# A change to a kernel

A Trainium2 kernel in raw Bass. Each change is traced through the code before it is run; then its result is given, and at the end why.

## The inputs

From the reference program:

~~~python
D_MODEL = 1024
BATCH = 1
SEQ = 1024
DEPTH = 1
DEC_BATCH = 8
DEC_SEQ = 4
PAST_LEN = 8192
PAGE_SIZE = 128
HEAD_DIM = 64
N_HEADS = 8
D_ATTN = N_HEADS * HEAD_DIM
D_CONV = D_MODEL - D_ATTN
CONV_WIDTH = 3
WINDOWS = (128, 512, 2048)
DILATIONS = (1, 4, 16)
MAX_WINDOW = max(WINDOWS)
Q_BLOCK = 128
D_IN = 3 * D_ATTN + 3 * D_CONV
D_FF = -(-8 * D_MODEL // (3 * 256)) * 256
RMS_EPS = 1e-6
ATTN_SCALE = HEAD_DIM ** -0.5
NEG_INF = -1e30
kernel_name = "hymba_longnet_shortconv_step"
_drawn_inputs = setup_inputs
def setup_inputs(seed: int = 0) -> dict:
    key = jax.random.key(seed)
    ks = jax.random.split(key, 16)
    f32 = jnp.float32
    n_buf = min(MAX_WINDOW, PAST_LEN)
    def nrm(k, shape, scale):
        return jax.random.normal(k, shape, f32) * scale
    return {
        'x_prompt': nrm(ks[0], (BATCH, SEQ, D_MODEL), 1.0),
        'x_sample': nrm(ks[1], (DEC_BATCH, DEC_SEQ, D_MODEL), 1.0),
        'state_attn_k': nrm(ks[2], (DEPTH, DEC_BATCH, n_buf, N_HEADS, HEAD_DIM), 1.0),
        'state_attn_v': nrm(ks[3], (DEPTH, DEC_BATCH, n_buf, N_HEADS, HEAD_DIM), 1.0),
        'state_conv': nrm(ks[4], (DEPTH, DEC_BATCH, CONV_WIDTH - 1, D_CONV), 1.0),
        'norm_mix_g': 1.0 + nrm(ks[5], (DEPTH, D_MODEL), 0.01),
        'w_in': nrm(ks[6], (DEPTH, D_MODEL, D_IN), D_MODEL ** -0.5),
        'w_conv': nrm(ks[7], (DEPTH, CONV_WIDTH, D_CONV), CONV_WIDTH ** -0.5),
        'w_out': nrm(ks[8], (DEPTH, D_ATTN + D_CONV, D_MODEL), (D_ATTN + D_CONV) ** -0.5),
        'norm_ffn_g': 1.0 + nrm(ks[9], (DEPTH, D_MODEL), 0.01),
        'w_gate': nrm(ks[10], (DEPTH, D_MODEL, D_FF), D_MODEL ** -0.5),
        'w_up': nrm(ks[11], (DEPTH, D_MODEL, D_FF), D_MODEL ** -0.5),
        'w_down': nrm(ks[12], (DEPTH, D_FF, D_MODEL), D_FF ** -0.5),
        'norm_final_g': 1.0 + nrm(ks[13], (D_MODEL,), 0.01),
    }
def setup_inputs(seed=0):
    import zlib
    import numpy as np
    out = dict(_drawn_inputs(seed))
    spreads = {}
    factors = {'norm_mix_g': 3.827,
     'norm_ffn_g': 39.864,
     'norm_final_g': 30.028,
     'state_attn_k': 2.942,
     'state_attn_v': 3.572}
    for name, (base, spread) in spreads.items():
        noise = np.random.default_rng([zlib.crc32(name.encode()), seed]).standard_normal(out[name].shape)
        drawn = base * np.exp(spread * noise) if base else spread * noise
        out[name] = __import__('jax').numpy.asarray(drawn.astype(out[name].dtype))
    for name, factor in factors.items():
        out[name] = (out[name] * factor).astype(out[name].dtype)
    return out
~~~

## The kernel

This version passes the check below. Parts that the changes do not touch are left out, as marked.

~~~python
from contextlib import ExitStack
import numpy as np
import concourse.bass as bass
from concourse import mybir
F32 = mybir.dt.float32
F32R = mybir.dt.float32r
I32 = mybir.dt.int32
I16 = mybir.dt.int16
ALU = mybir.AluOpType
ACT = mybir.ActivationFunctionType
AX = mybir.AxisListType
P = 128
# ... lines 13 to 28 left out
HK = FT // 2
# ... lines 30 to 37 left out
QK_UNITS, V_UNITS, CONV_UNITS, OUT_UNITS = 8, 4, 12, 8
CONV0 = QK_UNITS + V_UNITS
OUT0 = CONV0 + CONV_UNITS
FFN0 = OUT0 + OUT_UNITS
# ... lines 42 to 45 left out
PAIR_FIRST, PAIR_END = 4, 20
PAIRS = list(range(PAIR_FIRST, PAIR_END, 2))
# ... lines 48 to 54 left out
def build(nc, xT, w, gains, taps, conv_state, state_k, state_v, yT, kT, v_out, conv_tail):
    with ExitStack() as ctx:
# ... lines 57 to 128 left out
        MOVING = {"P1": A11, "P2": A12, "P3": S4, "P4": A22, "P5": S1, "P6": S2, "P7": S3}
# ... lines 130 to 228 left out
        t_d = nc.dram_tensor("t_d", [HK, P, 2048], F32).ap()
# ... lines 230 to 239 left out
        sums_copied, sums_added, scratch_out = sem("sums_copied"), sem("sums_added"), sem("scratch_out")
# ... lines 241 to 286 left out
        def cols(c):
            return slice(CH * c, CH * (c + 1))
        def half(h):
            return slice(HT * h, HT * (h + 1))
        def quarter(c):
            return slice(QC * c, QC * (c + 1))
        def two_banks(b):
            return ps[:, b:b + 2, 0:QC]
        def slots(pos, n=1):
            return slice(512 * (pos % SLOTS), 512 * (pos % SLOTS) + 512 * n)
# ... lines 297 to 306 left out
        def half_unit(f, product):
# ... lines 308 to 314 left out
            return {"P1": g[:, 0:512], "P2": g[:, 512:1024], "P6": second_t, "P7": u[:, 0:512], "P5": first_t,
                    "P4": g[:, 512:1024], "P3": u[:, 512:1024]}[product]
        def half_slots(f, product):
            if product == "A4":
                at = slots(POS[f, product]).start
                return slice(at, at + 256)
            return slots(POS[f, product], 1 if f else 2)
        def free_slots(eng, pos, n):
            for before in range(pos - SLOTS, pos - SLOTS + n):
                if before < 0:
                    eng.wait_ge(job_done, jobs_through(FFN0 - RING + (before + SLOTS) // 2))
                elif before in SUB_AT:
# ... lines 327 to 363 left out
        def down_blocks(x, y):
            return w[DOWN0 + HK * x:DOWN0 + HK * x + HK].rearrange("k p n -> p k n")[:, :, 512 * y:512 * y + 512]
        def sums_blocks(product):
            return t_d.rearrange("k p n -> p k n")[:, :, 512 * W_SUMS[product]:512 * W_SUMS[product] + 512]
        def out_half(product, m):
            n, h = {"P1": (m, 0), "P2": (m, 0), "P6": (m, 1), "P4": (m, 1), "P5": (m + 4, 1), "P7": (m + 4, 1),
                    "P3": (m + 4, 0)}[product]
# ... lines 371 to 382 left out
        def _(sp):
# ... lines 384 to 415 left out
            def store_parts(j):
                n, c = QK_ORDER[j]
                tk = slice(CH * c, min(CH * c + CH, PROMPT))
                m = tk.stop - tk.start
                sp.wait_ge(row_lo_made, j + 1)
                for x, part in enumerate((row_hi, row_lo)):
                    sp.dma_start(qk_d[n, x, :, tk], f32(part[j % OUT_RING][:, 0:m])).then_inc(rows_stored[j % OUT_RING], 16)
# ... lines 423 to 438 left out
            for i in range(V_JOBS):
# ... lines 440 to 444 left out
                if i == 1:
                    unit(CONV0 + 2)
# ... lines 447 to 472 left out
                    load_values(7)
                    load_values(8)
                    load_values(9)
                if n == 6:
                    load_values(10)
                    load_values(11)
                    load_values(12)
                if n == 7:
                    load_values(13)
            unit(25)
            def load_part(place_, unit_, second, arrived):
                at = 512 if second else 0
                sp.dma_start(f32(place_), qk_d[unit_, :, :, at:at + 512].rearrange("x p t -> p x t")).then_inc(arrived, 16)
            def load_queries(g):
                if g:
                    sp.wait_ge(scored, KT * (g - 1) + 4)
                load_part(st_q[0], g, False, q_first_in)
            def load_keys_first(g):
                if g >= 2:
                    sp.wait_ge(scored, KT * (g - 1))
                load_part(st_k[g % 2], 4 + g, False, k_first_in[g % 2])
            def load_second(g):
                if g:
                    sp.wait_ge(scored, KT * g if g > 1 else 5)
                load_part(st_q[1] if g else q_begin, g, True, second_in)
                load_part(k_second if g else k_begin, 4 + g, True, second_in)
            def load_pair_values(g):
                if g >= 2:
                    sp.wait_ge(pv_done, 4 * (g - 1))
                sp.dma_start(st_v[g % 2], v_out[0:PROMPT, P * g:P * g + P].rearrange("(k p) n -> p k n", p=P)
                             ).then_inc(v_in[g % 2], 16)
            for s in range(OUT_RING):
                sp.wait_ge(rows_stored[s], 16 * ROWS_STORED[s])
            sp.wait_ge(s_scored, 8)
            sp.wait_ge(s_biased, 2)
            load_queries(0)
            load_keys_first(0)
            sp.wait_ge(job_done, jobs_through(OUT0 - RING))
            load_second(0)
            load_pair_values(0)
            sp.wait_ge(job_done, IN_JOBS)
            load_keys_first(1)
            load_queries(1)
            load_pair_values(1)
            load_second(1)
            load_keys_first(2)
            unit(26)
            load_pair_values(2)
            load_queries(2)
            load_second(2)
            load_keys_first(3)
            unit(27)
            load_pair_values(3)
# ... lines 526 to 534 stand in the diff
            for k in range(KT):
                sp.dma_start(res[:, k, :], xT[:, k, :]).then_inc(x_in[k], 16)
            for u in range(OUT0 + 3 + STAGE, FFN0):
                unit(u)
            sp.wait_ge(y_out, 16)
            def load_raw(what, f):
                at, no = RAW_AT[what, f], RAW_NO[what, f]
                if no == 1 and at < STAGE:
                    sp.wait_ge(w_split, 2 * (FFN0 - STAGE + at) + 2)
                elif no > 1:
                    was, g = RAW_LOADS[at][no - 2]
                    for key in raw_used(was, g):
                        split_ready(sp, key)
                sp.dma_start(raws[at], w[FFN0 + LOAD[what, f]]).then_inc(raw_in[at], 16)
            def store_hidden(h, f):
                sp.wait_ge((hidden1, hidden2)[h], f + 1)
                if f >= 2:
                    sp.wait_ge(h_out[h][f % 2], 16 * (f // 2))
                sp.dma_start(h_d[h, :, f, :].rearrange("p (x t) -> p x t", x=2), b2_of(f) if h else b1[f % 2]
                             ).then_inc(h_out[h][f % 2], 16)
            def put_away(k):
                sp.dma_start(res_d[:, k, :], res[:, k, :]).then_inc(scratch_out, 16)
            def load_hidden(name, piece):
                i, j = int(name[1]) - 1, int(name[2]) - 1
                k, n = 4 * piece, 3 if piece == 2 else 4
                f = HK * j + k
                sp.dma_start(place(HOME[name][k], n).rearrange("p (k t) -> p k t", k=n),
                             h_d[i, :, f:f + n, :]).then_inc(part_in_a[name][piece], 16)
            def load_down(n):
                s = STEP_ORDER[n]
                i, k = divmod(s, HK)
                if n >= DOWN_RAWS:
                    low_ready(sp, STEP_ORDER[n - DOWN_RAWS], 0)
                product = DOWN_PRODUCTS[i]
                if product in W_PLAIN:
                    x, y = W_PLAIN[product]
                    source = w[DOWN0 + HK * x + k][:, 512 * y:512 * y + 512]
                else:
                    source = t_d[k][:, 512 * W_SUMS[product]:512 * W_SUMS[product] + 512]
                sp.dma_start(down_words(s), source).then_inc(down_in[n % DOWN_RAWS], 16)
            for f in range(2):
                load_raw("gate", f)
                load_raw("up", f)
            load_raw("gate", 2)
            store_hidden(0, 0)
            store_hidden(1, 0)
            sp.wait_ge(y_done, 2 * KT)
            put_away(0)
            put_away(1)
            load_raw("up", 2)
            load_raw("gate", 3)
            store_hidden(1, 1)
            put_away(2)
            put_away(3)
            load_raw("up", 3)
            put_away(4)
            put_away(5)
            store_hidden(0, 1)
            load_raw("gate", 4)
            put_away(6)
            put_away(7)
            store_hidden(0, 2)
            store_hidden(1, 2)
            load_raw("up", 4)
            sp.wait_ge(scratch_out, 16 * KT)
            load_raw("gate", 5)
            load_raw("up", 5)
            for a in PAIRS:
                n = a + 2
                store_hidden(0, a - 1)
                store_hidden(1, a - 1)
                load_raw(*(("gate", n) if n < PAIR_END else ("up", n)))
                load_raw(*(("up", n) if n < PAIR_END else ("gate", n)))
                if n < PAIR_END:
                    load_raw("gate", n + 1)
# ... lines 610 to 615 stand in the diff
            sp.wait_ge(sub_done, SUBS * len(PAIRS))
            split_ready(sp, (PAIR_END - 1, "P3"))
            for k in range(KT):
# ... lines 619 to 625 stand in the diff
            load_down(1)
            sp.wait_ge(gate_done, GATE_NO[FT - 1, "P1"])
            load_hidden("a11", 0)
            split_ready(sp, (FT - 1, "P5"))
            load_down(2)
            split_ready(sp, (FT - 1, "P6"))
            sp.wait_ge(t_made, T_BASE[FT - 1] + 4)
            load_down(3)
            split_ready(sp, (FT - 1, "P4"))
            load_down(4)
            load_down(5)
            split_ready(sp, (FT - 1, "P3"))
            load_down(6)
            load_down(7)
            load_hidden("a22", 0)
            sp.wait_ge(gate_done, GATE_NO[FT - 1, "P2"])
            load_hidden("a11", 1)
            sp.wait_ge(gate_done, GATE_NO[FT - 1, "P6"])
            load_hidden("a21", 0)
            load_hidden("a22", 1)
            load_hidden("a21", 1)
            sp.wait_ge(gate_done, GATE_NO[FT - 1, "P5"])
            load_hidden("a11", 2)
            load_hidden("a21", 2)
            for s in range(DOWN_RAWS, DOWN_RAWS + 4):
                load_down(s)
            store_hidden(0, FT - 1)
            store_hidden(1, FT - 1)
            sp.wait_ge(h_out[1][1], 16 * HK)
            load_hidden("a22", 2)
            for s in range(DOWN_RAWS + 4, DOWN_RAWS + 10):
                load_down(s)
            sp.wait_ge(h_out[0][1], 16 * HK)
            for piece in range(3):
                load_hidden("a12", piece)
            for s in range(DOWN_RAWS + 10, DOWN_STEPS):
                load_down(s)
# ... lines 663 to 671 left out
        def _(pool):
# ... lines 673 to 677 left out
            def split(u, slot, stage, arrived, released, hi=None, lo=None):
                pool.wait_ge(w_in[stage], arrived)
                if u == OUT0:
# ... lines 681 to 686 left out
                pool.wait_ge(w_split, 2 * u + 1)
                pool.tensor_tensor(lo, w_stage[:, stage, :], f32(hi), ALU.subtract).then_inc(w_split, 1)
            def straight(u):
                if QK_UNITS < u < CONV0:
                    split(u, None, u % STAGE, 16 * (u // STAGE + 1), None, v_hi[u - QK_UNITS], v_lo[u - QK_UNITS])
                    return
                before = u - 2 * RING if CONV0 <= u < CONV0 + 2 else u - RING
                if u == CONV0 + 2:
                    before = QK_UNITS
                if u in (OUT0 + 3, OUT0 + 4):
                    split(u, None, u % STAGE, 16 * (u // STAGE + 1), None, *late_units[u - OUT0 - 3])
                    return
                if u >= OUT0 + 5:
                    split(u, u - OUT0 - 5, u % STAGE, 16 * (u // STAGE + 1), jobs_through(u - 5))
                    return
                split(u, u % RING, u % STAGE, 16 * (u // STAGE + 1), jobs_through(before) if u >= RING else None)
            pool.wait_ge(part_in, 16)
            pool.tensor_copy(w_hi[:, 0, 0:256], w_stage[:, 0, 0:256]).then_inc(part_split, 1)
            pool.wait_ge(part_split, 1)
            pool.tensor_tensor(w_lo[:, 0, 0:256], w_stage[:, 0, 0:256], f32(w_hi[:, 0, 0:256]), ALU.subtract
                               ).then_inc(part_split, 1)
            pool.wait_ge(w_in[0], 16)
            pool.tensor_copy(w_hi[:, 0, 256:1024], w_stage[:, 0, 256:1024]).then_inc(w_split, 1)
            pool.wait_ge(w_split, 1)
            pool.tensor_tensor(w_lo[:, 0, 256:1024], w_stage[:, 0, 256:1024], f32(w_hi[:, 0, 256:1024]), ALU.subtract
                               ).then_inc(w_split, 1)
            pool.iota(row_i[:, 0:1], pattern=[[0, 1]], base=0, channel_multiplier=1)
            pool.iota(col_i[:, :], pattern=[[1, 16]], base=0, channel_multiplier=0)
            pool.iota(head_i, pattern=[[1, HEADS], [0, HD]], base=0, channel_multiplier=0)
            pool.iota(own_i[:, :, :], pattern=[[16, 2], [-1, SAMP]], base=0, channel_multiplier=0)
            pool.iota(key_i[:, 0:KEYS - PAST + FAR], pattern=[[-16, FAR // 16], [-1, NT]], base=PAST, channel_multiplier=0)
            pool.iota(key_i[:, KEYS - PAST + FAR:], pattern=[[-1, PAST - FAR]], base=PAST - FAR, channel_multiplier=0)
            pool.iota(age_i[:, :], pattern=[[-1, 1024]], base=896, channel_multiplier=1).then_inc(made, 1)
            pool.memset(q_blk[:, :, :, :], 0.0).then_inc(q_zeroed, 1)
            pool.wait_ge(sq_added, KT - 1)
            straight(2)
            def conv_low(p):
# ... lines 724 to 740 stand in the diff
                    pool.wait_ge(s_scored, 8)
                if t >= 4:
                    pool.wait_ge(turned, SUMS_FILL[(t - 4) // 2] + 1)
                x = 2 * (t % 4)
                pool.tensor_copy(recip[t % 4].rearrange("p (h d) -> p h d", h=2),
                                 row_rec[:, x:x + 2].unsqueeze(2).broadcast_to([P, 2, HD])).then_inc(spread, 1)
            def mixed_parts(u):
                g, q = u // 4, 256 * (u % 4)
                pool.wait_ge(mixed, u + 1)
                pool.tensor_copy(act_hi[:, g, q:q + 256], o_mixed[u % 2]).then_inc(mix_hi, 1)
                pool.wait_ge(mix_hi, u + 1)
                pool.tensor_tensor(act_lo[:, g, q:q + 256], o_mixed[u % 2], f32(act_hi[:, g, q:q + 256]),
                                   ALU.subtract).then_inc(mix_lo, 1)
            for g in range(STEPS // KT):
                b = KT * g
                spread_reciprocals(b)
                if g:
                    mixed_parts(4 * g - 2)
                spread_reciprocals(b + 1)
                if g:
                    straight(OUT0 + g - 1)
                spread_reciprocals(b + 2)
                spread_reciprocals(b + 3)
                if g:
                    mixed_parts(4 * g - 1)
                else:
                    conv_low(3)
                spread_reciprocals(b + 4)
                spread_reciprocals(b + 5)
                mixed_parts(4 * g)
                mixed_parts(4 * g + 1)
                spread_reciprocals(b + 6)
# ... lines 773 to 778 stand in the diff
                pool.tensor_tensor(w_lo_row[:, cols_], half_unit(f, product), f32(w_hi_row[:, cols_]), ALU.subtract
                                   ).then_inc(half_split, 1)
            def down_lows(s):
                for x, (source, (hi, lo)) in enumerate(((down_words(s), down_weights(s)), (down_source(s), down_moving(s)))):
                    pool.wait_ge(down_high, 2 * AT[s] + x + 1)
                    pool.tensor_tensor(lo, source, f32(hi), ALU.subtract).then_inc(pool_low, 1)
            def weight_sums(f):
                g, u = raw("gate", f), raw("up", f)
                raw_ready(pool, "gate", f)
                raw_ready(pool, "up", f)
                if f == PAIR_END:
                    split_ready(pool, (f - 2, "P5"))
                    pool.wait_ge(t_made, T_BASE[f])
                elif f > 1:
                    split_ready(pool, (f - 1, "P5"))
                    split_ready(pool, (f - 1, "P6"))
                    pool.wait_ge(t_made, T_BASE[f])
                pool.tensor_tensor(t1, u[:, 0:512], g[:, 0:512], ALU.subtract).then_inc(t_made, 1)
                pool.wait_ge(t_made, T_BASE[f] + 1)
                pool.tensor_tensor(t2, u[:, 512:1024], t1, ALU.subtract).then_inc(t_made, 1)
                pool.tensor_tensor(u[:, 0:512], u[:, 512:1024], u[:, 0:512], ALU.subtract).then_inc(t_made, 1)
            def last_weight_sum(f):
                g = raw("gate", f)
                split_ready(pool, (f, "P2"))
                pool.wait_ge(t_made, T_BASE[f] + 3)
                pool.tensor_tensor(g[:, 512:1024], g[:, 512:1024], t2, ALU.subtract).then_inc(t_made, 1)
            def second_hidden(f):
                pool.wait_ge(silu2, f + 1)
                pool.wait_ge(up2, f)
                pool.tensor_tensor(b2_of(f), b2_of(f), b3_of(f), ALU.mult).then_inc(hidden2, 1)
            def third_sum(f):
                u = raw("up", f)
                pool.wait_ge(pair_sum, pair_sums(f, "t", 0))
                pool.tensor_tensor(u[:, 0:512], u[:, 512:1024], u[:, 0:512], ALU.subtract).then_inc(t_made, 1)
            def fourth_sum_of(f):
                g = raw("gate", f)
                split_ready(pool, (f - f % 2, "A4" if f % 2 else "A1"))
                pool.wait_ge(pair_sum, pair_sums(f, "t", 1) if f % 2 else pair_sums(f, "blocks", 3))
                pool.tensor_tensor(g[:, 512:1024], g[:, 512:1024], weight_t(f)[1], ALU.subtract).then_inc(t_made, 1)
            def pair_ahead(a):
                weight_low(a, "P1")
                weight_low(a + 1, "P1")
                weight_low(a, "A1")
                second_hidden(a - 2) if a > PAIR_FIRST else second_hidden(a - 1)
                third_sum(a)
                weight_low(a, "P6")
                weight_low(a, "A2")
                if a > PAIR_FIRST:
                    second_hidden(a - 1)
                third_sum(a + 1)
                weight_low(a + 1, "P6")
# ... lines 830 to 844 stand in the diff
            weight_low(1, "P1")
            weight_low(1, "P2")
            last_weight_sum(1)
            weight_low(1, "P7")
            weight_low(2, "P1")
            weight_low(1, "P4")
            weight_low(1, "P6")
            weight_low(1, "P3")
            second_hidden(1)
            last_weight_sum(2)
            weight_low(2, "P5")
            weight_low(2, "P4")
            weight_low(2, "P3")
            weight_low(3, "P1")
            weight_sums(3)
            weight_low(3, "P2")
            last_weight_sum(3)
            for product in ("P6", "P7", "P5"):
                weight_low(3, product)
            second_hidden(2)
            weight_low(3, "P4")
            weight_low(3, "P3")
            pair_ahead(PAIR_FIRST)
# ... lines 868 to 873 stand in the diff
                weight_low(a, "P5")
                weight_low(a, "P4")
                weight_low(a, "P3")
                for product in ("P7", "P5", "P4", "P3"):
                    weight_low(a + 1, product)
                if a + 2 < PAIR_END:
                    pair_ahead(a + 2)
            f = PAIR_END
            weight_low(f, "P1")
            weight_sums(f)
            weight_low(f, "P2")
            last_weight_sum(f)
            second_hidden(f - 2)
            weight_low(f, "P6")
            weight_low(f, "P7")
            second_hidden(f - 1)
            weight_low(f, "P5")
            weight_low(f, "P4")
            weight_low(f, "P3")
            weight_low(f + 1, "P1")
            weight_sums(f + 1)
            weight_low(f + 1, "P2")
            last_weight_sum(f + 1)
            for product in ("P6", "P7", "P5"):
                weight_low(f + 1, product)
            second_hidden(f)
            weight_low(f + 1, "P4")
            weight_low(f + 1, "P3")
            for step in range(POOL_STEPS - 1):
                down_lows(step)
            second_hidden(f + 1)
            down_lows(POOL_STEPS - 1)
            pool.wait_ge(last_sq, 16)
            for k in range(4, KT):
                pool.tensor_scalar(res[:, k, quarter(3)], res[:, k, quarter(3)], g_sb[:, 2, k:k + 1], None, ALU.mult
                                   ).then_inc(pool_done, 1)
            pool.wait_ge(row_moved, 1)
            for k in (6, 7):
                pool.wait_ge(pool_done, k - 3)
                pool.tensor_tensor(y_last[:, k, :], res[:, k, quarter(3)], sq_part[0], ALU.mult).then_inc(pool_done, 1)
        @block.tensor
        def _(pe):
            def unit_ready(u):
                pe.wait_ge(w_split, 2 * u + 2)
            def three_pass(out, unit_slot, k, wcols, rhs_hi, rhs_lo, first, last):
# ... lines 919 to 922 left out
            def tile_job(bank, c, slot):
                for k in range(KT):
                    mm = three_pass(ps[:, bank, 0:CH], slot, k, slice(P * k, P * k + P),
# ... lines 926 to 929 left out
            for k in range(KT):
# ... lines 931 to 933 left out
                for c in range(NC):
                    mm = three_pass(ps[:, IN_BANK + c, 0:CH], 0, k, slice(P * k, P * k + P),
# ... lines 936 to 996 left out
            def own_values():
                pe.wait_ge(own_copied, 2)
                for k in range(KT):
                    u, wc = k // 2, slice(512 * (k % 2), 512 * (k % 2) + 512)
# ... lines 1001 to 1003 left out
            for tt in range(VT - 1):
                tk = slice(P * tt, P * tt + P)
# ... lines 1006 to 1009 left out
                for k in range(KT):
# ... lines 1011 to 1013 left out
                    wc = slice(512 * (k % 2), 512 * (k % 2) + 512)
# ... lines 1015 to 1023 left out
            def scores(t):
# ... lines 1025 to 1037 left out
                for x, half in enumerate(sorted(score_halves(t))):
                    width = max(256, min(n - 512 * x, 512))
                    keys = (k_second if g else k_begin) if x else st_k[g % 2]
                    for y, z in ((0, 0), (0, 1), (1, 0)):
                        for h in range(2):
                            r = slice(HD * h, HD * h + HD)
# ... lines 1044 to 1069 left out
            def values(u):
# ... lines 1071 to 1078 left out
                for k in range(i + 1):
                    at = P if k == i else 0
                    for h in range(2):
                        r = slice(HD * h, HD * h + HD)
# ... lines 1083 to 1085 left out
            def out_job(j):
                n, c = OUT_ORDER[j]
                unit_ready(OUT0 + n)
# ... lines 1089 to 1098 left out
                for i, k in enumerate((4, 5, 6, 7, 0, 1, 2, 3)):
# ... lines 1100 to 1102 left out
                    wk, tk = slice(P * k, P * k + P), quarter(c)
# ... lines 1104 to 1118 left out
            def last_conv_part(x):
                for k in (2 * x, 2 * x + 1):
                    mm = three_pass(ps[:, conv_bank(CONV_JOBS - 1), 0:CH], (CONV_UNITS - 1) % RING, k,
                                    slice(P * k, P * k + P), act_hi[:, k, cols(NC - 1)], act_lo[:, k, cols(NC - 1)],
# ... lines 1123 to 1125 left out
            for cj in range(CONV_JOBS - 1):
                n, c = divmod(cj, NC)
                if c == 0:
                    unit_ready(CONV0 + n)
# ... lines 1130 to 1249 left out
            def plain_job(product):
# ... lines 1251 to 1254 left out
                elif product == "U1":
                    pe.wait_ge(h_done, OUT_JOBS)
                elif product == "G2":
# ... lines 1258 to 1263 left out
                for x in range(2):
                    out, tk = ps[:, bank + x, 0:QC], slice(QC * x, QC * x + QC)
                    for k in range(KT):
# ... lines 1267 to 1273 left out
                        wk = slice(P * k, P * k + P)
# ... lines 1275 to 1278 left out
            def gate_job(f, product):
                bank = {"P2": 4, "P4": 0, "P7": 0}.get(product, 6 if f % 2 else 2)
                split_ready(pe, (f, product))
                if product == "P1":
                    if f == 1:
                        pe.wait_ge(silu1, 1)
                    elif f == 2:
# ... lines 1286 to 1288 left out
                elif product == "P2":
# ... lines 1290 to 1292 left out
                    elif f == PAIR_END:
# ... lines 1294 to 1296 left out
                elif product == "P7":
# ... lines 1298 to 1301 left out
                elif product == "P6":
                    pe.wait_ge(p1_kept, f)
                elif product == "P5":
                    pe.wait_ge(u2_kept, f)
                elif product == "P3":
                    pe.wait_ge(up2, f)
                elif product == "P4":
# ... lines 1309 to 1313 left out
                for x in range(2):
                    out, tk = ps[:, bank + x, 0:QC], slice(QC * x, QC * x + QC)
                    for k in range(4):
                        if f == 1 and x == 0 and product in FIRST_LOWS:
                            pe.wait_ge(dve_lo, FIRST_LOWS[product] + k + 1)
                        wk = slice(P * k, P * k + P)
# ... lines 1320 to 1323 left out
            def sub_jobs(a, name):
                split_ready(pe, (a, name))
                at = half_slots(a, name).start
                for i, p in enumerate(SUB_SLOTS[name[1]]):
# ... lines 1328 to 1330 left out
                    else:
                        pe.wait_ge(gate1, PAIR_FIRST - 1)
                    if a == PAIR_FIRST and p in BLOCK_LOWS:
# ... lines 1334 to 1337 left out
                    for k in range(2):
                        wk = slice(at + 256 * i + P * k, at + 256 * i + P * k + P)
# ... lines 1340 to 1344 left out
            def bank_free(i, m):
                if i:
                    pe.wait_ge(down_put, TILES[i] - 4 + m + 1)
                elif m == 0:
                    pe.wait_ge(gate2, FT - 1)
                elif m == 1:
                    pe.wait_ge(hidden1, FT - 1)
                elif m == 2:
# ... lines 1353 to 1357 left out
            def down_tile(s, m, x):
# ... lines 1359 to 1361 left out
                out, wk, tk = ps[:, 2 * m + x, 0:QC], slice(P * m, P * m + P), slice(QC * x, QC * x + QC)
# ... lines 1363 to 1390 left out
            for what in ORDER:
                if what[0] == 0:
                    plain_job(what[1])
                elif what[1][0] == "A":
# ... lines 1395 to 1431 left out
        def _(act):
# ... lines 1433 to 1462 left out
            act.wait_ge(raw_lo, KT)
            copy(x_own[:, :, SAMP:2 * SAMP], act_lo[:, :, PROMPT:TOK]).then_inc(own_copied, 1)
            act.wait_ge(col_put, VT)
            for j in range(QK_JOBS, QK_JOBS + V_JOBS):
                if j == QK_JOBS + V_JOBS - 2:
                    act.wait_ge(job_done, QK_JOBS + V_JOBS)
                    copy(v_low, ps[SAMP:2 * SAMP, OWN_BANK, :]).then_inc(own_copied, 1)
                    act.wait_ge(v_summed, 1)
                act.wait_ge(job_done, j + 1)
                act.wait_ge(rows_stored[j % OUT_RING], 16 * rows_stored_by(j - OUT_RING))
                if j - OUT_RING < QK_JOBS:
                    act.wait_ge(kept, kept_through(j - OUT_RING))
                i = j - QK_JOBS
                tt, vb = divmod(i, 2)
                m = P if tt < VT - 1 else SAMP
                r = r_col[0:m, tt:tt + 1]
                src = ps[0:m, IN_BANK + tt % 6, 256 * vb:256 * vb + 256]
                if tt == VT - 1:
                    src = v_low[:, 256 * vb:256 * vb + 256]
                    act.activation(v_s[:, 256 * vb:256 * vb + 256], src, ACT.Copy, scale=r).then_inc(own_copied, 1)
                act.activation(out32[0:m, j % OUT_RING, 0:256], src, ACT.Copy, scale=r).then_inc(val_copied, 1)
            def sample_exp(b):
                act.wait_ge(s_biased, b + 1)
                act.activation(s_row, s_row, ACT.Exp, scale=-1.0, bias=s_neg[:, b:b + 1],
                               accum_out=s_sum[:, b:b + 1]).then_inc(s_exped, 1)
            def sample_turned(b):
                act.wait_ge(s_turned, b + 1)
                if b:
                    act.wait_ge(s_pv, KBLK)
                copy(s_turn[:, 0:4, :], ps[:, 0, :].rearrange("p (i r) -> p i r", i=4)).then_inc(s_copied, 1)
                copy(s_turn[:, 4:7, :], ps[:, 1, 0:384].rearrange("p (i r) -> p i r", i=3)).then_inc(s_copied, 1)
                copy(s_turn[0:SAMP, 7, :], ps[0:SAMP, 1, 384:512]).then_inc(s_copied, 1)
            def conv_high(p):
                if p == 1:
                    for j in range(QK_JOBS - OUT_RING, QK_JOBS):
                        act.wait_ge(rows_stored[j % OUT_RING], 16 * rows_stored_by(j))
                act.wait_ge(b_used, NC * p + NC)
# ... lines 1500 to 1507 stand in the diff
            conv_high(1)
            conv_high(2)
            def exponential(t, h):
                x = 2 * (t % 4) + h
                act.wait_ge(biased, 2 * t + h + 1)
                act.activation(prow(t, h), prow(t, h), ACT.Exp, scale=-1.0, bias=row_neg[:, x:x + 1],
                               accum_out=row_sum[:, x:x + 1]).then_inc(exped, 1)
            def turned_copies(t):
                for f in STEP_FILLS[t]:
                    if copies(f)[0] == 0:
                        act.wait_ge(turned, f + 1)
                        if t >= 4:
                            act.wait_ge(pv_done, t // 2 - 1)
                        if t % KT == 1:
                            copy(*first_tile(f))
                        copy(*fill_tiles(f)).then_inc(act_copied, 1)
            def sums_copy(u):
                act.wait_ge(turned, SUMS_FILL[u] + 1)
                if u >= 2:
                    act.wait_ge(mix_lo, u - 1)
                copy(*fill_tiles(SUMS_FILL[u])).then_inc(act_copied, 1)
            def exponentials(t):
                exponential(t, 0)
                exponential(t, 1)
            for g in range(STEPS // KT):
                b = KT * g
                if g:
                    sums_copy(4 * g - 2)
                    turned_copies(b - 2)
                    turned_copies(b - 1)
                exponentials(b)
                exponentials(b + 1)
                if g:
                    exponentials(b + 2)
                    exponentials(b + 3)
                    turned_copies(b)
                    turned_copies(b + 1)
# ... lines 1545 to 1580 left out
            def keep_u2(f):
                act.wait_ge(gate_done, GATE_NO[f, "P6"])
                if f not in PAIRED:
                    act.wait_ge(h_out[1][(f - 1) % 2], 16 * ((f - 1) // 2 + 1))
                elif f > PAIR_FIRST:
# ... lines 1586 to 1607 left out
            def weight_high(f, product):
# ... lines 1609 to 1611 left out
                elif product in ("U", "P3"):
                    raw_ready(act, "up", f)
                elif product == "A1":
                    raw_ready(act, "gate", f)
                elif product == "A4":
                    raw_ready(act, "gate", f + 1)
                elif product[0] == "A":
                    act.wait_ge(pair_sum, pair_sums(f, "blocks", 2 if product == "A2" else 3))
                elif f in PAIRED and product in ("P7", "P4"):
                    act.wait_ge(t_made, pair_t_made(f, 3 if product == "P7" else 4))
                elif f in PAIRED:
                    act.wait_ge(pair_sum, pair_sums(f, "t", ("P5", "P6").index(product)))
                else:
                    act.wait_ge(t_made, T_BASE[f] + ("P5", "P6", "P7", "P4").index(product) + 1)
                copy(w_hi_row[:, half_slots(f, product)], half_unit(f, product)).then_inc(half_hi, 1)
            def down_highs(s):
# ... lines 1628 to 1630 left out
                if s in EXTRA_NO:
                    if product == "P4":
# ... lines 1633 to 1635 left out
                elif RING_NO[s] < SLOTS:
# ... lines 1637 to 1640 left out
                if product in ("P1", "P2", "P4"):
# ... lines 1642 to 1686 left out
            weight_high(1, "P4")
            weight_high(1, "P6")
# ... lines 1689 to 1704 left out
            weight_high(2, "P6")
            weight_high(1, "P3")
# ... lines 1707 to 1711 left out
            weight_high(2, "P4")
            weight_high(2, "P3")
# ... lines 1714 to 1727 left out
            weight_high(3, "P6")
# ... lines 1729 to 1731 left out
            weight_high(3, "P4")
            keep_p1(3)
            weight_high(3, "P3")
            silu_first(3)
            next_high(PAIR_FIRST, 0)
# ... lines 1737 to 1740 left out
            next_high(PAIR_FIRST, 1)
            block_high(2)
            next_high(PAIR_FIRST, 2)
            next_high(PAIR_FIRST, 3)
            next_high(PAIR_FIRST, 4)
            silu_second(3)
            block_high(3)
            next_high(PAIR_FIRST, 5)
            for a in PAIRS:
# ... lines 1750 to 1756 left out
                weight_high(a, "P4")
                keep_u2(a + 1)
                weight_high(a, "P3")
# ... lines 1760 to 1764 left out
                weight_high(a + 1, "P4")
                weight_high(a + 1, "P3")
# ... lines 1767 to 1775 left out
            for f in range(PAIR_END, FT - 1):
                keep_p1(f)
                weight_high(f, "P3")
# ... lines 1779 to 1783 left out
                weight_high(f + 1, "P6")
# ... lines 1785 to 1787 left out
                weight_high(f + 1, "P4")
            keep_p1(FT - 1)
            weight_high(FT - 1, "P3")
# ... lines 1791 to 1800 left out
            def late_square(h, m):
# ... lines 1802 to 1808 left out
                elif h:
# ... lines 1810 to 1856 left out
        def _(dve):
# ... lines 1858 to 1978 left out
            for j in range(QK_JOBS + V_JOBS):
# ... lines 1980 to 1991 left out
                if j < QK_JOBS and QK_ORDER[j][1] == NC - 1:
# ... lines 1993 to 1995 left out
                    if n < 4:
                        for hh in range(2):
                            r = slice(HD * hh, HD * hh + HD)
# ... lines 1999 to 2144 left out
            def heavy_steps(g):
# ... lines 2146 to 2151 left out
                elif b + KT < STEPS:
# ... lines 2153 to 2243 left out
            def second_gate(f):
                dve.wait_ge(gate_done, GATE_NO[f, "P4"])
                dve.wait_ge(u2_kept, f)
                dve.tensor_tensor(b2_of(f), two_banks(0), b2_of(f), ALU.add).then_inc(gate2, 1)
            def first_hidden(f):
                dve.wait_ge(gate_done, GATE_NO[f, "P3" if f else "U1"])
# ... lines 2250 to 2260 left out
            def third_weight_sum():
# ... lines 2262 to 2265 left out
                split_ready(dve, (1, "P6"))
# ... lines 2267 to 2273 left out
            def put_sub(a, p):
# ... lines 2275 to 2279 left out
                elif p == "p4":
# ... lines 2281 to 2285 left out
            def pair_t_sums(f):
# ... lines 2287 to 2290 left out
                if f == PAIR_FIRST:
                    split_ready(dve, (f - 1, "P5"))
                    dve.wait_ge(t_made, THIRD_BASE)
                elif f > PAIR_FIRST + 1:
# ... lines 2295 to 2299 left out
            def pair_second_sums(a):
# ... lines 2301 to 2303 left out
                if a > PAIR_FIRST:
# ... lines 2305 to 2311 left out
            def block_step(n):
# ... lines 2313 to 2324 left out
                elif n == 1:
# ... lines 2326 to 2330 left out
                elif n == 2:
# ... lines 2332 to 2360 left out
            def put_down(i, m):
# ... lines 2362 to 2364 left out
                elif i == 2:
# ... lines 2366 to 2396 left out
            def last_normals(q, ks):
                dve.wait_ge(last_spread, q + 1)
                for k in ks:
# ... lines 2400 to 2474 left out
            first_low(2, "P6")
# ... lines 2476 to 2487 left out
            pair_t_sums(PAIR_FIRST)
            pair_second_sums(PAIR_FIRST)
# ... lines 2490 to 2492 left out
            pair_t_sums(PAIR_FIRST + 1)
# ... lines 2494 to 2587 left out
        self.base, self.per, self.turns = it * per, per, turns
# ... lines 2589 to 2612 left out
PRODUCTS = ["P1", "P2", "P6", "P7", "P5", "P4", "P3"]
FIRST_GATES = [(0, "G1"), (0, "U1"), (1, "P1"), (1, "P2"), (0, "G2"), (0, "U2"), (1, "P7"), (2, "P1"), (1, "P4"), (1, "P6"),
               (2, "P2"), (1, "P5"), (2, "P7"), (2, "P6"), (1, "P3"), (2, "P5"), (2, "P4"), (2, "P3")]
FIRST_POS = {(0, "G"): 0, (0, "U"): 2, (1, "P1"): 4, (1, "P2"): 5, (1, "P7"): 10, (2, "P1"): 11, (1, "P4"): 6, (1, "P6"): 7,
             (2, "P2"): 8, (1, "P5"): 9, (2, "P7"): 12, (2, "P6"): 13, (1, "P3"): 14, (2, "P5"): 15, (2, "P4"): 16, (2, "P3"): 17}
# ... lines 2618 to 2621 left out
PAIR_ORDER = [(0, "P1"), (1, "P1"), (0, "A1"), (0, "P6"), (0, "A2"), (1, "P6"), (0, "A3"), (0, "P7"), (0, "A4"), (0, "P5"),
              (0, "P4"), (0, "P3"), (1, "P7"), (1, "P5"), (1, "P4"), (1, "P3")]
PRODUCTS_AHEAD = ["P1", "P2", "P6", "P7", "P5", "P4"]
PAIRED = range(PAIR_FIRST, PAIR_END)
# ... lines 2626 to 2629 left out
DOWN0 = FFN0 + len(LOADS)
RAW_AT = {(what, f): (2 * f + x) % 3 for f in range(PAIR_FIRST) for x, what in enumerate(("gate", "up"))}
# ... lines 2632 to 2636 left out
THIRD_BASE = 4 * (PAIR_FIRST - 1)
# ... lines 2638 to 2640 left out
DVE_LOWS = [(2, "P2"), (1, "P5"), (2, "P7"), (2, "P6")]
def sub_no(a, p):
    return SUBS * ((a - PAIR_FIRST) // 2) + SUB_ORDER.index(p) + 1
def pair_sums(f, kind, i):
    return 8 * ((f - PAIR_FIRST) // 2) + (3 if kind == "blocks" else 1 + 6 * (f % 2)) + i
def pair_t_made(f, i):
    return THIRD_BASE + 4 * ((f - PAIR_FIRST) // 2) + {3: 1, 4: 3}[i] + f % 2
# ... lines 2648 to 2672 left out
DOWN_PRODUCTS = ["P1", "P6", "P5", "P3", "P2", "P7", "P4"]
# ... lines 2674 to 2679 left out
DOWN_FROM = {"P1": "a11", "P6": "a11", "P5": "s1", "P3": "s1", "P2": "a12", "P7": "a21", "P4": "a22"}
W_PLAIN = {"P1": (0, 0), "P3": (1, 1), "P2": (1, 0)}
W_SUMS = {"P5": 0, "P7": 1, "P4": 2, "P6": 3}
MINUS = ["P5", "P3", "P7"]
# ... lines 2684 to 2689 left out
SUMS_NO = {(n, k): 3 * k + x for k in range(HK) for n, x in (("P5", 1), ("P7", 2), ("P6", 3))}
SUMS_NO.update({("P3", k): 3 * HK + k + 1 for k in range(HK)})
SPLIT = ["P2", "P4"]
# ... lines 2693 to 2698 left out
    for i, product in enumerate(DOWN_PRODUCTS):
# ... lines 2700 to 2711 left out
def raw_used(what, f):
    if f == 0:
        return [(0, "G" if what == "gate" else "U")]
    if what == "up":
        return [(f, "P3"), (f, "P7")]
    return [(f, "P4")]
# ... lines 2718 to 2721 left out
FIRST_LOWS = {"P7": 16, "P6": 20, "P5": 24, "P3": 28}
OUT_BANKS = 4
def jobs_through(u):
    if u < QK_UNITS:
        return QK_ORDER.index((u, NC - 1)) + 1
    if u < CONV0:
        return QK_JOBS + V_JOBS
    if u < OUT0:
        return QK_JOBS + V_JOBS + NC * (u - CONV0 + 1)
    return IN_JOBS + OUT_ORDER.index((u - OUT0, 3)) + 1
# ... lines 2732 to 2844 left out
~~~

## The check

Each version is built for the chip and then run in the instruction-level simulator with its race detector on. The run must end, and the outputs must be finite and agree with the reference within bounds. A version can fail by a data race, a semaphore race, a deadlock, NaN or inf, wrong values, a read of memory that it has not written, or a refusal by the build. The simulator fills memory that was never written with NaN and refuses most reads of bytes that still belong to an earlier tile.

## Change 1, to the kernel above

~~~diff
--- before.py
+++ after.py
@@ -526,9 +526,8 @@
             load_queries(3)
             load_second(3)
             unit(28)
-            sp.wait_ge(sums_added, 16 * 8)
-            for product in ("P6", "P4"):
-                sp.dma_start(sums_blocks(product), sums_blocks("P5")).then_inc(sums_copied, 16)
+            sp.dma_start(sums_blocks("P5"), down_blocks(0, 0)).then_inc(sums_copied, 16)
+            sp.dma_start(sums_blocks("P7"), down_blocks(0, 1)).then_inc(sums_copied, 16)
             sp.wait_ge(turned, fills_through(STEPS - 1))
             sp.wait_ge(tail_done, 4)
             sp.dma_start(conv_tail, tail_sb[:, :, :]).then_inc(y_out, 16)
@@ -610,6 +609,10 @@
                 load_raw("up", n + 1)
                 store_hidden(0, a)
                 store_hidden(1, a)
+                if a == PAIR_FIRST:
+                    sp.wait_ge(sums_added, 16 * 4)
+                    for product in ("P6", "P4"):
+                        sp.dma_start(sums_blocks(product), sums_blocks("P5")).then_inc(sums_copied, 16)
             store_hidden(0, PAIR_END - 1)
             store_hidden(1, PAIR_END - 1)
             load_raw("gate", FT - 1)
@@ -619,7 +622,7 @@
                 sp.dma_start(res[:, k, :], res_d[:, k, :]).then_inc(x_in[k], 16)
             store_hidden(0, FT - 2)
             store_hidden(1, FT - 2)
-            sp.wait_ge(sums_added, 16 * 20)
+            sp.wait_ge(sums_added, 16 * 10)
             split_ready(sp, (FT - 2, "P3"))
             split_ready(sp, (FT - 2, "P7"))
             load_down(0)
@@ -724,17 +727,13 @@
                 pool.wait_ge(conv_hi, p + 1)
                 pool.tensor_tensor(pair_lo[:, p, :], acc_c, f32(pair_hi[:, p, :]), ALU.subtract).then_inc(conv_lo, 1)
             def add_block(product, x, y, part):
-                ks = slice(3 * part, min(3 * part + 3, HK))
+                ks = slice(6 * part, min(6 * part + 6, HK))
                 pool.dma_start(sums_blocks(product)[:, ks, :], down_blocks(x, y)[:, ks, :], accum_op=ALU.add
                                ).then_inc(sums_added, 16)
             for u in range(3, OUT0):
                 straight(u)
                 if u >= CONV0 + 5 and (u - CONV0 - 5) % 3 == 0:
                     conv_low((u - CONV0 - 5) // 3)
-                if u == CONV0 + 4:
-                    pool.wait_ge(sums_copied, 32)
-                if u >= CONV0 + 4:
-                    add_block(*(("P5", 0, 1) if u % 2 else ("P7", 1, 1)), (u - CONV0 - 4) // 2)
             def spread_reciprocals(t):
                 pool.wait_ge(rec_done, t + 1)
                 if t == 0:
@@ -773,6 +772,23 @@
                 spread_reciprocals(b + 7)
             for u in (STEPS // 2 - 2, STEPS // 2 - 1):
                 mixed_parts(u)
+            def add_sums_behind(a):
+                if a == PAIR_FIRST:
+                    add_block("P7", 1, 1, 1)
+                elif a == PAIR_FIRST + 2:
+                    pool.wait_ge(sums_copied, 64)
+                    add_block("P4", 1, 1, 0)
+                elif a == PAIR_FIRST + 4:
+                    add_block("P4", 1, 1, 1)
+                elif a == PAIR_FIRST + 6:
+                    add_block("P6", 1, 1, 0)
+                elif a == PAIR_FIRST + 8:
+                    add_block("P6", 1, 1, 1)
+                elif a == PAIR_FIRST + 10:
+                    pool.wait_ge(sums_added, 16 * 8)
+                    add_block("P4", 1, 0, 0)
+                elif a == PAIR_FIRST + 12:
+                    add_block("P4", 1, 0, 1)
             def weight_low(f, product):
                 pool.wait_ge(half_hi, HI_NO[f, product])
                 cols_ = half_slots(f, product)
@@ -830,15 +846,13 @@
             pool.wait_ge(pv_done, STEPS // 2)
             straight(OUT0 + 3)
             straight(OUT0 + 4)
-            pool.wait_ge(sums_copied, 64)
-            for part in range(4):
-                add_block("P4", 1, 1, part)
-                add_block("P6", 1, 1, part)
-                if part < FFN0 - OUT0 - 5:
-                    straight(OUT0 + 5 + part)
-            pool.wait_ge(sums_added, 16 * 16)
-            for part in range(4):
-                add_block("P4", 1, 0, part)
+            pool.wait_ge(sums_copied, 32)
+            straight(OUT0 + 5)
+            add_block("P5", 0, 1, 0)
+            straight(OUT0 + 6)
+            add_block("P5", 0, 1, 1)
+            straight(OUT0 + 7)
+            add_block("P7", 1, 1, 0)
             weight_low(0, "G")
             weight_low(0, "U")
             weight_sums(1)
@@ -868,6 +882,7 @@
             for a in PAIRS:
                 fourth_sum_of(a)
                 weight_low(a, "A3")
+                add_sums_behind(a)
                 weight_low(a, "P7")
                 weight_low(a, "A4")
                 fourth_sum_of(a + 1)
@@ -1500,8 +1515,6 @@
                 copy(pair_hi[:, p, :], acc_c).then_inc(conv_hi, 1)
             sample_exp(0)
             sample_turned(0)
-            act.dma_start(sums_blocks("P5"), down_blocks(0, 0)).then_inc(sums_copied, 16)
-            act.dma_start(sums_blocks("P7"), down_blocks(0, 1)).then_inc(sums_copied, 16)
             conv_high(0)
             sample_exp(1)
             sample_turned(1)
~~~

### Trace

1. Hunks in order.
 - SP: the `sums_added` 16*8 wait and the P6/P4 copies after `unit(28)` go. The P5 and P7 copies (`sums_copied`) take their place.
 - SP pair loop: at `a == PAIR_FIRST`, wait for `sums_added` 64, then copy P5 to P6 and P4.
 - SP before `load_down(0)`: the wait falls from 320 to 160.
 - Pool `add_block`: parts are 6 rows, not 3. The adds and the `sums_copied` 32 wait leave the unit loop.
 - Pool: new `add_sums_behind(a)`, called after `weight_low(a, "A3")`.
 - Pool before `weight_low(0, "G")`: P5 part 0, P5 part 1 and P7 part 0 are placed among `straight(OUT0 + 5..7)`. The 64 and 256 waits and the P4/P6 adds go.
 - Act: its two copies go.
 - Memory touched: DRAM `t_d` and input `w` only.

2. Constants. D_FF = ceil(8192/768)*256 = 11*256 = 2816. The names FT and HK rest on left-out lines, but `HK = FT // 2` with 128-wide tiles gives FT = 22 and HK = 11. PAIRS is 4, 6, ..., 18. CONV0 = 12, OUT0 = 24, FFN0 = 32.

3. Do the parts cover all rows? `ks = slice(6 * part, min(6 * part + 6, HK))`: part 0 is rows 0-5 and part 1 is rows 6-10. Every (product, x, y) must appear with parts 0 and 1:
 - P5 (0,1): 0 and 1, before the FFN.
 - P7 (1,1): 0 before the FFN, 1 at a=4.
 - P4 (1,1): 0 at a=6, 1 at a=8.
 - P6 (1,1): 0 at a=10, 1 at a=12.
 - P4 (1,0): 0 at a=14, 1 at a=16.
 At a=18 no branch matches. That makes 10 adds, or 160, which agrees with the new SP wait. The old count was 4 parts times 5 = 20, or 320.

4. Values. P5 = B00+B01 and P7 = B01+B11. P6 = P5+B11, and P4 = P5+B11+B10. The old code formed the same sums in the same order of addition per element, so the results do not move.

5. Are the first copies finished before an add reads and rewrites them? SP issues both copies, each `.then_inc(sums_copied, 16)`. Pool runs `pool.wait_ge(sums_copied, 32)` before any `add_block`. Only those two increments can exist then: the next two sit behind `sums_added` 64, which needs Pool's adds. So 32 means both copies have landed in full. The Trainium skill's page "DMA: Bandwidth & Descriptors" warns that DMAs in flight on one semaphore can fill each other's counts. Waiting for the whole total avoids that.

6. Are P5's adds complete before SP copies P5? SP waits for 16*4. The first four adds are P5/0, P5/1, P7/0 and P7/1. The fifth, at a=6, follows `pool.wait_ge(sums_copied, 64)`, whose increments come after this SP wait. No fifth add can contribute to the 64, so both P5 parts have landed.

7. Are the copies to P4 and P6 complete before their adds? The 64 wait at a=6 is 32 plus both new copies in full. P6's adds at a=10 and 12 come later on the same Pool stream, behind that wait.

8. P4 receives two accumulates on the same rows. The skill's DMA page says an accumulate reads and later writes, with nothing holding the bytes between. At a=14 Pool waits for 16*8. The adds issued before it are P5 two, P7 two, P4 two, P6 two = 8, so all are complete. P4 (1,0) parts 0 and 1 cover disjoint rows. All other pairs in flight differ in rows or in 512-column group.

9. Can SP's wait at a=4 hang? Before it SP runs `store_hidden(1, 4)`, which waits for `hidden2` 5. That comes from `second_hidden(4)` in `pair_ahead(6)`, called at the end of Pool's a=4 trip. Pool issued `add_sums_behind(4)` earlier in that same trip, right after A3. By the time SP arrives, the fourth add is issued and depends on no engine instruction. This wait ends.

10. Can Pool's wait for 64 at a=6 hang? SP must reach the end of its a=4 trip, so it needs:
 - `load_raw` of gate/up 6 and 7. These release on splits of earlier weights. Pool's `third_sum(7)` in `pair_ahead(6)` already needs the pair sum made from tile 7's up block, so those loads precede Pool's a=6 trip.
 - `store_hidden(0, 4)`, which needs `hidden1` 5 from Vector. Its P3 product of tile 4 has its low part at Pool's `weight_low(4, "P3")`, already done.
 - `store_hidden(1, 4)`, which needs `second_hidden(4)`, already done.
 The `h_out` waits are on earlier stores. SP's next loads (tiles 8, 9) come after its copies, and the copies complete on their own. Nothing SP needs lies behind Pool's wait, so it closes.

11. Can Pool's `sums_copied` 32 wait before `straight(OUT0 + 5)` hang? SP issues the copies after `unit(28)`. Unit 28 is what `straight(OUT0 + 4)` consumes just before, so SP is past or just at that place. SP's next waits (`turned`, `tail_done`) are after the copies. Units 29 to 31 come from `range(OUT0 + 3 + STAGE, FFN0)`, unchanged. `pool.wait_ge(pv_done, STEPS // 2)` has already passed.

12. Waits that went with removed blocks.
 - SP lost `sums_added` 128, which told it that Pool had issued through unit 23. SP then writes `res`. `unit` is left out, but Pool's `straight(27)` and `straight(28)` come after all attention work, and SP's `turned` wait for the last step remains. Staging slots alternate, as the first late unit 29 = 27 + STAGE shows with STAGE = 2, so loading 28 has to follow the split of 26, which Pool does in the g=3 trip, past unit 23. Whether `unit` states it is on a left-out line.
 - Pool lost `sums_added` 256 and the early 64. They protected only the P4 chain, now covered by the wait at a=14.
 - Act lost two DMA issues and no wait.

13. Is the final read of `t_d` safe? `load_down` reads P5, P7, P4 and P6 columns. All its calls follow SP's `wait_ge(sums_added, 16 * 10)`, the full total. The copies are covered transitively: Pool saw 64 before the fifth add. Pool's a=16 add needs nothing behind that SP wait, since SP's pair loop is already finished or serving it.

14. Legality. `accum_op` stays on Pool, as SWDGE requires. Plain copies on SP are HWDGE. An add has 128*6 = 768 runs of 2 KiB, about 48 per engine per side. A full copy has 128*11 = 1408 runs, 88 per engine, far under 65,535. `add_sums_behind` is defined before its use, and no SBUF grows.

15. Weighing. No fault was found. The riskiest new access is SP copying P5 into P6 and P4 in mid-FFN. It is closed by `sp.wait_ge(sums_added, 16 * 4)` together with Pool's 64 wait at a=6, which keeps the count unambiguous. What remains is left-out lines that might use these semaphores or have relied on the removed SP wait. The forecast is that this version passes.

Verdict before the run: it passes the check (chance of passing: 88 in 100).

### Result

The version was refused by the build.

~~~text
ValueError: This dma_start needs 97 read and 49 write descriptors per DMA engine (16 in use): one per contiguous run of the last dimension (two reads per run, because it accumulates), plus one for the semaphore. On the nc.gpsimd queue each engine's descriptor ring holds 63 (dynamic_dma_scratch_size / 16 - 1). Split it into several dma_starts, or make the runs longer. Too many descriptors (out, then in_) for APs t_d and in_w with shapes [128, 6, 512] and [128, 6, 512]; aps [[2048, 128], [262144, 6], [1, 512]] and [[1024, 128], [131072, 6], [1, 512]]
  line 2847, in kernel: build(nc, *args)
  line 674, in build: @block.gpsimd
  line 851, in _: add_block("P5", 0, 1, 0)
  line 731, in add_block: pool.dma_start(sums_blocks(product)[:, ks, :], down_blocks(x, y)[:, ks, :], accum_op=ALU.add
~~~

## Trying a fix

The build stops at `add_block("P5", 0, 1, 0)`. Each engine's descriptor ring on the `nc.gpsimd` queue holds 63, and the DMA needs 97 reads and 49 writes. The change widened `ks` to six rows: 128 * 6 = 768 runs, 48 per engine; two reads per run for the accumulate plus one gives 97, and 48 + 1 gives 49. Part 1, with five rows, would need 81 reads. Three rows need 49, as before the change; four need 65, too many. Every add goes through `add_block`, so one loop there, issuing two DMAs of at most three rows, mends all ten calls and keeps their new places. Each call then adds 32 to `sums_added`, so the three waits for 4, 10 and 8 adds must count 8, 20 and 16.

~~~diff
--- before.py
+++ after.py
@@ -611,5 +611,5 @@
                 store_hidden(1, a)
                 if a == PAIR_FIRST:
-                    sp.wait_ge(sums_added, 16 * 4)
+                    sp.wait_ge(sums_added, 16 * 8)
                     for product in ("P6", "P4"):
                         sp.dma_start(sums_blocks(product), sums_blocks("P5")).then_inc(sums_copied, 16)
@@ -623,5 +623,5 @@
             store_hidden(0, FT - 2)
             store_hidden(1, FT - 2)
-            sp.wait_ge(sums_added, 16 * 10)
+            sp.wait_ge(sums_added, 16 * 20)
             split_ready(sp, (FT - 2, "P3"))
             split_ready(sp, (FT - 2, "P7"))
@@ -728,7 +728,8 @@
                 pool.tensor_tensor(pair_lo[:, p, :], acc_c, f32(pair_hi[:, p, :]), ALU.subtract).then_inc(conv_lo, 1)
             def add_block(product, x, y, part):
-                ks = slice(6 * part, min(6 * part + 6, HK))
-                pool.dma_start(sums_blocks(product)[:, ks, :], down_blocks(x, y)[:, ks, :], accum_op=ALU.add
-                               ).then_inc(sums_added, 16)
+                for piece in (2 * part, 2 * part + 1):
+                    ks = slice(3 * piece, min(3 * piece + 3, HK))
+                    pool.dma_start(sums_blocks(product)[:, ks, :], down_blocks(x, y)[:, ks, :], accum_op=ALU.add
+                                   ).then_inc(sums_added, 16)
             for u in range(3, OUT0):
                 straight(u)
@@ -786,5 +787,5 @@
                     add_block("P6", 1, 1, 1)
                 elif a == PAIR_FIRST + 10:
-                    pool.wait_ge(sums_added, 16 * 8)
+                    pool.wait_ge(sums_added, 16 * 16)
                     add_block("P4", 1, 0, 0)
                 elif a == PAIR_FIRST + 12:
~~~

Pieces start at rows 0, 3, 6 and 9, and none needs more than 49 of the 63 descriptors. The waits cover all adds issued by then: 8 before the SP copies, 16 before the second P4 adds, 20 before `load_down(0)`. The total of 320 is that of the passing kernel. What remains is an ordering fault that the refusal hid, likely in left-out lines that relied on the removed SP wait. That is a modest risk. Chance of passing: 86 in 100.

The patched version passed the check.

The run confirms that pieces of at most three rows build, and that the moved copies and adds run without a race or a deadlock; it was not run on a chip. The patch cures the fault and adds no order: the rescaled waits cover the same adds. It gives up the one-transfer part, so the adds are 20 transfers again, in the change's new places. The four edits were only tested together.

## Why change 1 failed

The rule that decides the case is the ring size of the gpsimd queue, set against the doubled reads of an accumulating transfer; both come from the message. The Trainium skill's "Debugging Trainium Hangs" also lists too many descriptors for the carveout on the Pool queue apart from the 65,535 of SP and Activation. Before the change, `ks = slice(3 * part, min(3 * part + 3, HK))` kept every add inside the ring.

On a chip. The build refuses this version, so no program exists and nothing reaches a chip.

The trace in hindsight. Step 14 went wrong. It visited the right line, counted "128*6 = 768 runs of 2 KiB, about 48 per engine per side", and closed with "far under 65,535". Two things were assumed. The first was that an accumulate costs one read per run, although the DMA page says that it reads its destination as well. The second was that 65,535 bounds a Pool transfer; that page states it for DMAs issued from SP or ACT.

The printed code gave a hint too: the passing kernel cut 11 rows into parts of 3, and the change doubled the part while keeping `accum_op=ALU.add` on `pool.dma_start`. That constant needed a reason before it was enlarged.

The ordering in steps 5 to 8 holds on the printed lines, and the patched version passed with the same placement and each `sums_added` count doubled. Step 12 misstates one removed wait, without bearing on this refusal: the early 64 was `pool.wait_ge(sums_copied, 64)`, which held the adds into both P4 and P6 until their copies had landed. The wait at a=6 takes over that duty, as step 7 says, and the wait at a=14 replaces only the 256.

To carry over. When a change enlarges a DMA on the gpsimd queue, count the contiguous runs per engine on each side, double the reads if it accumulates, and add one to each side for the semaphore. Then compare both sides with that queue's own descriptor ring (63 here), not with the 65,535 of SP and ACT.
